# A change to a kernel

A Trainium2 kernel in Tile for eight cores. Each change is traced through the code before it is run; then its result is given, and at the end why.

## The inputs

From the reference program:

~~~python
D_MODEL = 1024
BATCH = 1
SEQ = 256
DEPTH = 2
N_MEM = 256
N_MIXERS = 2
N_CONV_LAYERS = (DEPTH + 1) // 2
N_NSA_LAYERS = DEPTH // 2
CONV_WIDTH = 3
NSA_HEADS = 16
NSA_HEAD_DIM = D_MODEL // NSA_HEADS
NSA_KV_GROUPS = 4
NSA_HPG = NSA_HEADS // NSA_KV_GROUPS
CMP_BLOCK = 32
CMP_STRIDE = 16
CMP_HIDDEN = 2 * NSA_HEAD_DIM
SEL_BLOCK = 64
SEL_TOPK = 16
SEL_FORCE = 1.0e4
WINDOW = 512
Q_BLOCK = 128
XATTN_HEADS = 4
XATTN_HEAD_DIM = 128
XATTN_WIDTH = XATTN_HEADS * XATTN_HEAD_DIM
MIX_WIDTH = D_MODEL + XATTN_WIDTH
CONV_IN_WIDTH = 3 * D_MODEL + XATTN_WIDTH
NSA_IN_WIDTH = (NSA_HEADS * NSA_HEAD_DIM + 6 * NSA_KV_GROUPS * NSA_HEAD_DIM
                + 3 * NSA_HEADS + XATTN_WIDTH)
FFN_HIDDEN = ((8 * D_MODEL + 3 * 256 - 1) // (3 * 256)) * 256
REL_BUCKETS = 32
REL_MAX_DIST = 128
RMS_EPS = 1e-6
NEG = -1e30
kernel_name = "hybrid_shortconv_nsa_interleaved"
_drawn_inputs = setup_float32
def setup_float32(seed: int = 0) -> dict:
    key = jax.random.key(0)
    ks = jax.random.split(key, 24)
    nrm = lambda k, shape, fan_in: jax.random.normal(k, shape, jnp.float32) * (fan_in ** -0.5)
    gain = lambda k, shape: 1.0 + 0.1 * jax.random.normal(k, shape, jnp.float32)
    return {
        "x": jax.random.normal(ks[0], (BATCH, SEQ, D_MODEL), jnp.float32),
        "mem": jax.random.normal(ks[1], (BATCH, N_MEM, D_MODEL), jnp.float32),
        "norm_mix_g": gain(ks[2], (DEPTH, D_MODEL)),
        "norm_mem_g": gain(ks[3], (DEPTH, D_MODEL)),
        "norm_ffn_g": gain(ks[4], (DEPTH, D_MODEL)),
        "norm_final_g": gain(ks[5], (D_MODEL,)),
        "w_in_conv": nrm(ks[6], (N_CONV_LAYERS, D_MODEL, CONV_IN_WIDTH), D_MODEL),
        "conv_w": nrm(ks[7], (N_CONV_LAYERS, CONV_WIDTH, D_MODEL), CONV_WIDTH),
        "w_in_nsa": nrm(ks[8], (N_NSA_LAYERS, D_MODEL, NSA_IN_WIDTH), D_MODEL),
        "cmp_pos_k": 0.1 * jax.random.normal(ks[9], (N_NSA_LAYERS, CMP_BLOCK, NSA_HEAD_DIM), jnp.float32),
        "cmp_w1_k": nrm(ks[10], (N_NSA_LAYERS, CMP_BLOCK * NSA_HEAD_DIM, CMP_HIDDEN), CMP_BLOCK * NSA_HEAD_DIM),
        "cmp_w2_k": nrm(ks[11], (N_NSA_LAYERS, CMP_HIDDEN, NSA_HEAD_DIM), CMP_HIDDEN),
        "cmp_pos_v": 0.1 * jax.random.normal(ks[12], (N_NSA_LAYERS, CMP_BLOCK, NSA_HEAD_DIM), jnp.float32),
        "cmp_w1_v": nrm(ks[13], (N_NSA_LAYERS, CMP_BLOCK * NSA_HEAD_DIM, CMP_HIDDEN), CMP_BLOCK * NSA_HEAD_DIM),
        "cmp_w2_v": nrm(ks[14], (N_NSA_LAYERS, CMP_HIDDEN, NSA_HEAD_DIM), CMP_HIDDEN),
        "rel_bias": 0.5 * jax.random.normal(ks[15], (REL_BUCKETS, NSA_HEADS), jnp.float32),
        "w_mem_kv": nrm(ks[16], (DEPTH, D_MODEL, 2 * XATTN_WIDTH), D_MODEL),
        "w_out": nrm(ks[17], (DEPTH, MIX_WIDTH, D_MODEL), MIX_WIDTH),
        "w_ffn_in": nrm(ks[18], (DEPTH, D_MODEL, 2 * FFN_HIDDEN), D_MODEL),
        "w_ffn_out": nrm(ks[19], (DEPTH, FFN_HIDDEN, D_MODEL), FFN_HIDDEN),
    }
def setup_float32(seed=0):
    import zlib
    import numpy as np
    out = dict(_drawn_inputs(seed))
    spreads = {}
    factors = {'norm_mem_g': 5.544,
     'cmp_pos_k': 64.0,
     'cmp_pos_v': 3.762,
     'cmp_w1_k': 4.014,
     'cmp_w2_k': 3.787,
     'rel_bias': 2.959}
    for name, (base, spread) in spreads.items():
        noise = np.random.default_rng([zlib.crc32(name.encode()), seed]).standard_normal(out[name].shape)
        drawn = base * np.exp(spread * noise) if base else spread * noise
        out[name] = __import__('jax').numpy.asarray(drawn.astype(out[name].dtype))
    for name, factor in factors.items():
        out[name] = (out[name] * factor).astype(out[name].dtype)
    return out
def setup_inputs():
    return {k: jnp.asarray(v).astype(jnp.bfloat16) for k, v in setup_float32(0).items()}
~~~

## The kernel

This version passes the check below.

~~~python
import math
import numpy as np
from concourse import mybir, bass
A = mybir.AluOpType
AF = mybir.ActivationFunctionType
bf = mybir.dt.bfloat16
f32 = mybir.dt.float32
NEG = -1e30
EPS = 1e-6
def input_shard_spec():
    return {}
def _onehots():
    n = np.arange(512)
    nf = np.maximum(n, 1).astype(np.float32)
    large = 16 + (np.log(nf / np.float32(16)) / np.float32(math.log(8)) * np.float32(16)).astype(np.int32)
    bucket = np.where(n < 16, n, np.minimum(large, 31))
    fwd = np.zeros((33, 512), np.float32)
    rev = np.zeros((33, 512), np.float32)
    for i in range(512):
        d = i - 256
        fwd[bucket[d] if d >= 0 else 32, i] = 1.0
        d = 255 - i
        rev[bucket[d] if d >= 0 else 32, i] = 1.0
    return np.concatenate([fwd, rev], axis=1)
def kernel(tc, ins, outs):
    nc = tc.nc
    out = outs[0]
    G = [list(range(8))]
    import ml_dtypes
    oh_dram = nc.inline_tensor(_onehots().astype(ml_dtypes.bfloat16))
    ud = nc.dram_tensor("u_rep", [2, 128, 512], bf)
    with tc.sbuf_pool(name="sb", bufs=1) as P, tc.sbuf_pool(name="wk", bufs=2) as W2, \
            tc.psum_pool(name="ps", bufs=5) as PS, tc.psum_pool(name="pt", bufs=2) as PT, \
            tc.psum_pool(name="pw", bufs=1) as PW:
        sb = lambda shape, dt, name: P.tile(shape, dt, name=name)
        wk = lambda shape, dt, name: W2.tile(shape, dt, name=name)
        bank = lambda: PS.tile([128, 512], f32, name="p")
        tbank = lambda: PT.tile([128, 8, 128], bf, name="t")
        mm = nc.tensor.matmul
        V, S, PL, SP = nc.vector, nc.scalar, nc.gpsimd, nc.sync
        ex = []
        for l in range(4):
            for hf in range(2):
                rcv = sb([128, 8, 128], bf, f"rcv{l}{hf}")
                hT = sb([128, 8, 128], bf, f"hT{l}{hf}")
                ssr = sb([128, 8, 1], f32, f"ssr{l}{hf}")
                snd = sb([128, 8, 128], bf, f"snd{l}{hf}")
                hb = sb([128, 128], bf, f"hb{l}{hf}")
                ssb = sb([128, 1], f32, f"ssb{l}{hf}")
                ex.append((rcv, hT, ssr, snd, hb, ssb))
        with tc.collective(replica_groups=G, shared_outs=[t[:] for e in ex for t in e[:3]],
                           shared_ins=[t[:] for e in ex for t in e[3:]], sems=24) as cc:
            kp = lambda ap: ap.rearrange("(k p) c -> p k c", p=128)
            def load(name, ap, shape):
                t = sb(shape, bf, name)
                SP.dma_start(out=t[:], in_=ap)
                return t
            x_sb = sb([128, 2, 1024], bf, "x_sb")
            mem_sb = sb([128, 2, 1024], bf, "mem_sb")
            for t, nm in ((mem_sb, "mem"), (x_sb, "x")):
                for hf in range(2):
                    SP.dma_start(out=t[:, hf, :], in_=ins[nm][0, hf * 128:(hf + 1) * 128, :])
            pid = SP.partition_id()
            pidp = PL.partition_id()
            one_ = sb([128, 1], f32, "one_")
            V.memset(one_[:], 1.0)
            S.activation(one_[:], one_[:], AF.Exp)
            grp = pid // 2
            ident = sb([128, 128], bf, "ident")
            PL.memset(ident[:], 1.0)
            PL.affine_select(out=ident[:], in_=ident[:], compare_op=A.is_equal, fill=0.0, base=0,
                             pattern=[[-1, 128]], channel_multiplier=1)
            mhalf = sb([128, 4], f32, "mhalf")
            PL.memset(mhalf[:], -0.5)
            PL.memset(mhalf[:, 3:4], -1.0)
            fsc = sb([128, 2], f32, "fsc")
            PL.memset(fsc[:, 0:1], 4.0)
            PL.memset(fsc[:, 1:2], 2.0)
            nsc = sb([128, 3], f32, "nsc")
            PL.memset(nsc[:, 0:1], 1.0)
            PL.memset(nsc[:, 1:2], 64.0)
            PL.memset(nsc[:, 2:3], 4.0)
            ones = sb([128, 1], bf, "ones")
            PL.memset(ones[:], 1.0)
            identf = sb([128, 128], f32, "identf")
            PL.tensor_copy(identf[:], ident[:])
            grows = sb([64, 128], bf, "grows")
            V.memset(grows[:], 0.0)
            vp = sb([128, 258], f32, "vp")
            PL.memset(vp[:, 0:2], 0.0)
            S.dma_start(out=grows[0:8, :], in_=ins["norm_mix_g"][0].rearrange("(k p) -> k p", p=128))
            S.dma_start(out=grows[8:24, :], in_=ins["norm_mem_g"].rearrange("l (k p) -> (l k) p", p=128))
            oh = sb([33, 1024], bf, "oh")
            PL.dma_start(out=oh[:], in_=oh_dram[:])
            tab = sb([33, 2], bf, "tab")
            V.memset(tab[:], NEG)
            PL.dma_start(out=tab[0:32, :], in_=ins["rel_bias"][:, bass.ds(pidp * 2, 2)])
            PL.dma_start(out=grows[24:27, :], in_=ins["conv_w"][0, :, bass.ds(pidp * 128, 128)])
            PL.dma_start(out=grows[27:29, :], in_=ins["norm_ffn_g"][:, bass.ds(pidp * 128, 128)])
            PL.dma_start(out=grows[29:30, :], in_=ins["norm_mix_g"][1:2, bass.ds(pidp * 128, 128)])
            PL.dma_start(out=grows[30:31, :], in_=ins["norm_final_g"][bass.ds(pidp * 128, 128)].unsqueeze(0))
            PL.dma_start(out=grows[32:48, :], in_=ins["cmp_pos_k"][0].rearrange("(j a) d -> j (a d)", a=2))
            PL.dma_start(out=grows[48:64, :], in_=ins["cmp_pos_v"][0].rearrange("(j a) d -> j (a d)", a=2))
            def load_wkv(l):
                t = sb([128, 8, 192], bf, f"wkv{l}")
                wm = kp(ins["w_mem_kv"][l])
                SP.dma_start(out=t[:, :, 0:128], in_=wm[:, :, bass.ds(grp * 128, 128)])
                SP.dma_start(out=t[:, :, 128:192], in_=wm[:, :, bass.ds(pid * 64 + 512, 64)])
                return t
            def load_wo(l):
                wt_ = load(f"wot{l}", ins["w_out"][l, bass.ds(pid * 128, 128), :], [128, 1024])
                wm_ = load(f"wom{l}", ins["w_out"][l, bass.ds(pid * 64 + 1024, 64), :], [64, 1024])
                return wt_, wm_
            def load_wi(l, gu):
                wf = kp(ins["w_ffn_in"][l])
                SP.dma_start(out=wfi[l][:, :, gu * 352:gu * 352 + 352], in_=wf[:, :, bass.ds(pid * 352 + 2816 * gu, 352)])
            def load_wfo(l):
                SP.dma_start(out=wfo[l][:, 0:2, :], in_=ins["w_ffn_out"][l, bass.ds(pid * 352, 256), :].rearrange("(k p) c -> p k c", p=128))
                SP.dma_start(out=wfo[l][0:96, 2, :], in_=ins["w_ffn_out"][l, bass.ds(pid * 352 + 256, 96), :])
            wns = kp(ins["w_in_nsa"][0])
            def load_wn_kv(ids):
                for i in ids:
                    dst = {0: 128, 1: 192, 2: 256, 4: 320, 3: 512, 5: 576}[i]
                    SP.dma_start(out=wn[:, :, dst:dst + 64], in_=wns[:, :, bass.ds(grp * 64 + 1024 + i * 256, 64)])
            def load_w1(i):
                nm = "kv"[i]
                SP.dma_start(out=w1[:, i], in_=ins[f"cmp_w1_{nm}"][0].rearrange("(j p) c -> p j c", p=128))
                for a in range(2):
                    SP.dma_start(out=w2[:, i, a, :], in_=ins[f"cmp_w2_{nm}"][0])
            def gate(ap):
                tc.keep_in_program_order(PL.memset(ap, 0.0))
            wcv = kp(ins["w_in_conv"][0])
            wkv = [load_wkv(0), None]
            wq0 = load("wq0", wcv[:, :, bass.ds(grp * 128 + 3072, 128)], [128, 8, 128])
            wB = sb([128, 3, 8, 128], bf, "wB")
            for i in (1, 2, 0):
                SP.dma_start(out=wB[:, i], in_=wcv[:, :, bass.ds(pid * 128 + i * 1024, 128)])
            wo = [load_wo(0), None]
            xcol = load("xcol", ins["x"][0, :, bass.ds(pid * 128, 128)].rearrange("(k p) c -> p k c", p=128), [128, 2, 128])
            wfi = [sb([128, 8, 704], bf, f"wfi{l}") for l in range(2)]
            wfo = [sb([128, 3, 1024], bf, f"wfo{l}") for l in range(2)]
            wn = sb([128, 8, 646], bf, "wn")
            wgate = sb([128, 8, 48], bf, "wgate")
            w1 = sb([128, 2, 16, 128], bf, "w1")
            w2 = sb([128, 2, 2, 64], bf, "w2")
            load_wi(0, 0)
            def loads_1():
                gate(wfi[0][0:1, 0, 352:353])
                load_wi(0, 1)
            def loads_2():
                gate(wfo[0][0:1, 0, 0:1])
                load_wfo(0)
            def loads_3():
                gate(wn[0:1, 0, 0:1])
                SP.dma_start(out=wn[:, :, 0:128], in_=wns[:, :, bass.ds(pid * 128, 128)])
                load_wn_kv((0, 1))
            def loads_4():
                gate(wn[0:1, 0, 256:257])
                load_wn_kv((2, 4, 3, 5))
                SP.dma_start(out=wn[:, :, 384:512], in_=wns[:, :, bass.ds(grp * 128 + 2608, 128)])
                SP.dma_start(out=wgate[:], in_=wns[:, :, 2560:2608])
            def loads_5():
                gate(w1[0:1, 0, 0, 0:1])
                load_w1(0)
            def loads_6():
                gate(w1[0:1, 1, 0, 0:1])
                load_w1(1)
            def loads_7():
                t = sb([128, 8, 192], bf, "wkv1")
                gate(t[0:1, 0, 0:1])
                wm = kp(ins["w_mem_kv"][1])
                SP.dma_start(out=t[:, :, 0:128], in_=wm[:, :, bass.ds(grp * 128, 128)])
                SP.dma_start(out=t[:, :, 128:192], in_=wm[:, :, bass.ds(pid * 64 + 512, 64)])
                wkv[1] = t
            def loads_8():
                gate(wfi[1][0:1, 0, 0:1])
                wo[1] = load_wo(1)
                load_wi(1, 0)
                load_wi(1, 1)
                load_wfo(1)
            loads = {1: loads_1, 2: loads_2, 3: loads_3, 5: loads_4, 7: loads_5, 8: loads_6, 9: loads_7, 11: loads_8}
            def sumsq(src, dst, use_act):
                junk = wk([128, 1024], bf, "junk")
                if use_act:
                    S.activation(junk[:], src, AF.Square, accum_out=dst)
                else:
                    V.tensor_tensor_reduce(out=junk[:], in0=src, in1=src, scale=1.0, scalar=0.0,
                                           op0=A.mult, op1=A.add, accum_out=dst)
            def rms2(ss, r):
                V.tensor_scalar(ss[:], ss[:], 1.0 / 1024, EPS, op0=A.mult, op1=A.add)
                PL.tensor_tensor(r[:], ss[:], mhalf[:, 0:2], op=A.pow)
            wp = PW.tile([128, 512], f32, name="wp")
            def warm(n):
                for _ in range(n):
                    tc.keep_in_program_order(mm(wp[:], lhsT=ident[:], rhs=mem_sb[:, 0, 0:512], start=True, stop=True))
            tg = tbank()
            nc.tensor.transpose(tg[:, 0, 0:64], grows[:], ident[0:64, 0:64])
            gT = sb([128, 32], f32, "gT")
            V.tensor_copy(gT[:], tg[:, 0, 0:32])
            posT = sb([128, 32], bf, "posT")
            S.copy(posT[:], tg[:, 0, 32:64])
            BT = [sb([128, 256], bf, f"BT{h}") for h in range(2)]
            Bc = sb([128, 2, 2, 16], f32, "Bc")
            PL.memset(Bc[:], NEG)
            vmask = sb([128, 1], f32, "vmask")
            PL.memset(vmask[:], 1.0)
            PL.affine_select(out=vmask[:], in_=vmask[:], compare_op=A.is_ge, fill=0.0, base=-31,
                             pattern=[[0, 1]], channel_multiplier=1)
            rm = sb([128, 2], f32, "rm")
            rx = sb([128, 2], f32, "rx")
            ssm = sb([128, 2], f32, "ssm")
            ssx = sb([128, 2], f32, "ssx")
            memT = sb([128, 8, 256], bf, "memT")
            hn0 = [sb([128, 8, 128], bf, f"hn0{hf}") for hf in range(2)]
            for hf in range(2):
                t = tbank()
                for k in range(8):
                    nc.tensor.transpose(t[:, k, :], mem_sb[:, hf, k * 128:(k + 1) * 128], ident[:])
                V.tensor_copy(memT[:, :, hf * 128:(hf + 1) * 128], t[:])
                sumsq(mem_sb[:, hf, :], ssm[:, hf:hf + 1], True)
            rms2(ssm, rm)
            for hf in range(2):
                t = tbank()
                for k in range(8):
                    nc.tensor.transpose(t[:, k, :], x_sb[:, hf, k * 128:(k + 1) * 128], ident[:])
                V.tensor_tensor(hn0[hf][:], t[:], gT[:, 0:8].unsqueeze(2).to_broadcast([128, 8, 128]), op=A.mult)
                sumsq(x_sb[:, hf, :], ssx[:, hf:hf + 1], True)
            rms2(ssx, rx)
            def xattn_kv(l):
                for k in range(8):
                    V.tensor_scalar(wkv[l][:, k, :], wkv[l][:, k, :], gT[:, 8 + 8 * l + k:9 + 8 * l + k], None, op0=A.mult)
                kT = sb([128, 2, 256], bf, f"xkT{l}")
                vN = sb([128, 2, 64], bf, f"xvN{l}")
                kn = wk([128, 2, 2, 128], bf, "kn")
                p = bank()
                for m in range(2):
                    for k in range(8):
                        mm(p[:, m * 192:m * 192 + 192], lhsT=memT[:, k, m * 128:(m + 1) * 128],
                           rhs=wkv[l][:, k, :], start=k == 0, stop=k == 7)
                    S.activation(kn[:, 0, m, :], p[:, m * 192:m * 192 + 128], AF.Copy, scale=rm[:, m:m + 1])
                    V.scalar_tensor_tensor(kn[:, 1, m, :], in0=p[:, m * 192:m * 192 + 128], scalar=rm[:, m:m + 1],
                                           in1=kn[:, 0, m, :], op0=A.mult, op1=A.subtract)
                    S.activation(vN[:, m, :], p[:, m * 192 + 128:m * 192 + 192], AF.Copy, scale=rm[:, m:m + 1])
                t = tbank()
                for i in range(2):
                    for m in range(2):
                        nc.tensor.transpose(t[:, i * 2 + m, :], kn[:, i, m, :], ident[:])
                V.tensor_copy(kT[:].rearrange("p a b -> p (a b)"), t[:, 0:4, :].rearrange("p a b -> p (a b)"))
                return kT, vN
            SC = 128 ** -0.5
            def xattn(qT, kv, dst, psc, nsc):
                kT, vN = kv
                p = bank()
                mm(p[:, 0:256], lhsT=qT[0], rhs=kT[:, 0, :], start=True, stop=False)
                mm(p[:, 0:256], lhsT=qT[0], rhs=kT[:, 1, :], start=False, stop=False)
                mm(p[:, 0:256], lhsT=qT[1], rhs=kT[:, 0, :], start=False, stop=True)
                m = wk([128, 1], f32, "xm")
                V.reduce_max(m[:], p[:, 0:256], axis=mybir.AxisListType.X)
                V.tensor_scalar(m[:], m[:], nsc, None, op0=A.mult)
                pr = wk([128, 256], bf, "xp")
                sm = wk([128, 1], f32, "xsum")
                S.activation(pr[:], p[:, 0:256], AF.Exp, bias=m[:], scale=psc, accum_out=sm[:])
                V.reciprocal(sm[:], sm[:])
                V.tensor_scalar(pr[:], pr[:], sm[:], None, op0=A.mult)
                yield
                t = tbank()
                for i in range(2):
                    nc.tensor.transpose(t[:, i, :], pr[:, i * 128:(i + 1) * 128], ident[:])
                pT = wk([128, 2, 128], bf, "xpT")
                V.tensor_copy(pT[:], t[:, 0:2, :])
                for i in range(2):
                    mm(p[0:64, 256:384], lhsT=vN[:, i, :], rhs=pT[:, i, :], start=i == 0, stop=i == 1)
                S.copy(dst, p[0:64, 256:384])
            sem_i = [0]
            def bcast(dst, src, **kw):
                sem = cc.sems[sem_i[0]]
                sem_i[0] += 1
                n = cc.remote_dma_broadcast_einops(dst[:], src[:], remote_sem=sem, **kw)
                cc.wait_inc(sem, n, acquire=[dst[:]])
                if sem_i[0] in loads:
                    loads[sem_i[0]]()
            hres = sb([128, 256], f32, "hres")
            hresg = sb([128, 256], f32, "hresg")
            GC = (27, 29, 28, 30)
            def send(l, hf, p0, p1):
                snd = ex[l * 2 + hf][3]
                S.copy(snd[:, 0:4, :].rearrange("p a b -> p (a b)"), p0[:])
                V.tensor_copy(snd[:, 4:8, :].rearrange("p a b -> p (a b)"), p1[:])
                bcast(ex[l * 2 + hf][0], snd, rearrange="R p S f -> S p R f")
            def reduce(l, hf):
                rcv, hT, ssr, snd, hb, ssb = ex[l * 2 + hf]
                p = bank()
                for j in range(8):
                    mm(p[:, 0:128], lhsT=ident[:], rhs=rcv[:, j, :], start=j == 0, stop=j == 7)
                hr = hres[:, hf * 128:(hf + 1) * 128]
                hrg = hresg[:, hf * 128:(hf + 1) * 128]
                V.scalar_tensor_tensor(hb[:], in0=p[:, 0:128], scalar=gT[:, GC[l]:GC[l] + 1], in1=hrg, op0=A.mult, op1=A.add)
                bcast(hT, hb, repeat="R p f -> S p R f")
                V.tensor_tensor(hr, p[:, 0:128], hr, op=A.add)
                sq = wk([128, 128], bf, "sq")
                S.activation(sq[:], hr, AF.Square)
                mm(p[:, 128:129], lhsT=sq[:], rhs=ones[:], start=True, stop=True)
                V.tensor_scalar(ssb[:], p[:, 128:129], 1.0 / 1024, EPS / 8, op0=A.mult, op1=A.add)
                bcast(ssr, ssb, repeat="R p f -> S p R f")
                if l < 3:
                    PL.tensor_scalar(hrg, hr, gT[:, GC[l + 1]:GC[l + 1] + 1], None, op0=A.mult)
            def rstat(l, hf, sc, ex_col, n):
                u = wk([128, 1], f32, "u")
                V.reduce_sum(u[:], ex[l * 2 + hf][2][:].rearrange("p a b -> p (a b)"), axis=mybir.AxisListType.X)
                r = wk([128, 3], f32, "r3")
                if sc is None:
                    PL.tensor_tensor(r[:, 0:1], u[:], mhalf[:, 0:1], op=A.pow)
                else:
                    u3 = wk([128, 3], f32, "u3")
                    V.tensor_scalar(u3[:, 0:n], sc, u[:], None, op0=A.mult)
                    PL.tensor_tensor(r[:, 0:n], u3[:, 0:n], mhalf[:, ex_col:ex_col + n], op=A.pow)
                return r
            def mix_out(l, hf, tok, mo, wo):
                ps = [bank(), bank()]
                for j in range(8):
                    mm(ps[j // 4][:, (j % 4) * 128:(j % 4 + 1) * 128], lhsT=wo[0][:, j * 128:(j + 1) * 128],
                       rhs=tok, start=j % 4 == 0, stop=False)
                for j in range(8):
                    mm(ps[j // 4][:, (j % 4) * 128:(j % 4 + 1) * 128], lhsT=wo[1][:, j * 128:(j + 1) * 128],
                       rhs=mo, start=False, stop=j % 4 == 3)
                send(l, hf, ps[0], ps[1])
            def ffn(l, hf, lay):
                wi, wo = wfi[lay], wfo[lay]
                hT = ex[(l - 1) * 2 + hf][1]
                pg, pu = bank(), bank()
                for k in range(8):
                    mm(pg[:, 0:352], lhsT=hT[:, k, :], rhs=wi[:, k, 0:352], start=k == 0, stop=k == 7)
                rh = rstat(l - 1, hf, fsc[:], 2, 2)
                for k in range(8):
                    mm(pu[:, 0:352], lhsT=hT[:, k, :], rhs=wi[:, k, 352:704], start=k == 0, stop=k == 7)
                th = wk([128, 352], f32, "th")
                S.activation(th[:], pg[:, 0:352], AF.Tanh, scale=rh[:, 0:1])
                V.scalar_tensor_tensor(th[:], in0=th[:], scalar=1.0, in1=pg[:, 0:352], op0=A.add, op1=A.mult)
                a = wk([128, 352], bf, "a")
                V.scalar_tensor_tensor(a[:], in0=th[:], scalar=rh[:, 1:2], in1=pu[:, 0:352], op0=A.mult, op1=A.mult)
                yield
                t = tbank()
                for i, n in ((0, 128), (1, 128), (2, 96)):
                    nc.tensor.transpose(t[0:n, i, :], a[:, i * 128:i * 128 + n], ident[:])
                aT = wk([128, 3, 128], bf, "aT")
                V.tensor_copy(aT[:, 0:2, :], t[:, 0:2, :])
                S.copy(aT[0:96, 2, :], t[0:96, 2, :])
                ps = [bank(), bank()]
                for j in range(8):
                    for i, n in ((0, 128), (1, 128), (2, 96)):
                        mm(ps[j // 4][:, (j % 4) * 128:(j % 4 + 1) * 128], lhsT=wo[0:n, i, j * 128:(j + 1) * 128],
                           rhs=aT[0:n, i, :], start=i == 0, stop=i == 2)
                send(l, hf, ps[0], ps[1])
                yield
                reduce(l, hf)
                yield
            tokT = sb([128, 256], bf, "tokT")
            qT0 = sb([128, 2, 256], bf, "qT0")
            moT = [sb([64, 256], bf, f"moT{l}") for l in range(2)]
            cw = gT[:, 24:27]
            kvs = [None, None]
            def conv(hf):
                sl = slice(hf * 128, (hf + 1) * 128)
                vsl = slice(2 + hf * 128, 2 + (hf + 1) * 128)
                p = bank()
                for i, wi in enumerate((1, 2, 0)):
                    for k in range(8):
                        mm(p[:, i * 128:(i + 1) * 128], lhsT=wB[:, wi, k, :], rhs=hn0[hf][:, k, :], start=k == 0, stop=k == 7)
                cS = wk([128, 128], f32, "cS")
                bS = wk([128, 128], f32, "bS")
                V.tensor_tensor(cS[:], p[:, 0:128], R2[:, sl], op=A.mult)
                V.tensor_tensor(vp[:, vsl], p[:, 128:256], cS[:], op=A.mult)
                V.tensor_tensor(bS[:], p[:, 256:384], R1[:, sl], op=A.mult)
                cv = wk([128, 128], f32, "cv")
                V.tensor_scalar(cv[:], vp[:, hf * 128:hf * 128 + 128], cw[:, 0:1], None, op0=A.mult)
                V.scalar_tensor_tensor(cv[:], in0=vp[:, hf * 128 + 1:hf * 128 + 129], scalar=cw[:, 1:2], in1=cv[:], op0=A.mult, op1=A.add)
                V.scalar_tensor_tensor(cv[:], in0=vp[:, vsl], scalar=cw[:, 2:3], in1=cv[:], op0=A.mult, op1=A.add)
                V.tensor_tensor(tokT[:, sl], cv[:], bS[:], op=A.mult)
            def bias_tables():
                for h in range(2):
                    p = bank()
                    mm(p[:], lhsT=tab[:, h:h + 1].to_broadcast([33, 128]), rhs=oh[:, 512:1024], start=True, stop=True)
                    u = wk([128, 512], bf, "urep")
                    S.copy(u[:], p[:])
                    SP.dma_start(out=ud[h], in_=u[:])
                    src = ud[h].rearrange("a b -> (a b)")[127:127 + 128 * 511].rearrange("(a b) -> a b", b=511)[:, 0:256]
                    SP.dma_start(out=BT[h][:], in_=src)
                p = bank()
                for hf in range(2):
                    for c in range(7 if hf == 0 else 15):
                        o = 256 + hf * 128 - (16 * c + 31)
                        mm(p[:, hf * 32 + c * 2:hf * 32 + c * 2 + 2], lhsT=oh[:, o:o + 128], rhs=tab[:], start=True, stop=True)
                for hf in range(2):
                    n = 7 if hf == 0 else 15
                    V.tensor_copy(Bc[:, hf, :, 0:n], p[:, hf * 32:hf * 32 + 2 * n].rearrange("p (c h) -> p h c", h=2))
            warm(8)
            bias_tables()
            kvs[0] = xattn_kv(0)
            warm(4)
            psc = sb([128, 2], f32, "psc")
            nsc_ = sb([128, 2], f32, "nsc_")
            V.tensor_scalar(psc[:], rx[:], SC, None, op0=A.mult)
            V.tensor_scalar(nsc_[:], rx[:], -SC, None, op0=A.mult)
            R1 = sb([128, 256], f32, "R1")
            R2 = sb([128, 256], f32, "R2")
            p = bank()
            for hf in range(2):
                mm(p[:, hf * 128:(hf + 1) * 128], lhsT=rx[:, hf:hf + 1].to_broadcast([128, 128]), rhs=identf[:], start=True, stop=True)
            S.copy(R1[:], p[:, 0:256])
            S.activation(R2[:], p[:, 0:256], AF.Square)
            p = bank()
            for hf in range(2):
                sl = slice(hf * 128, (hf + 1) * 128)
                for k in range(8):
                    mm(p[:, sl], lhsT=wq0[:, k, :], rhs=hn0[hf][:, k, :], start=k == 0, stop=k == 7)
                S.copy(qT0[:, 0, sl], p[:, sl])
                V.tensor_tensor(qT0[:, 1, sl], p[:, sl], qT0[:, 0, sl], op=A.subtract)
            t = tbank()
            for hf in range(2):
                nc.tensor.transpose(t[:, hf, :], xcol[:, hf, :], ident[:])
            xcT = t[:, 0:2, :].rearrange("p a b -> p (a b)")
            S.copy(hres[:], xcT)
            PL.tensor_scalar(hresg[:], hres[:], gT[:, 27:28], None, op0=A.mult)
            hcon = sb([128, 5], f32, "hcon")
            def pos_const():
                p = bank()
                for i in range(2):
                    for j in range(16):
                        mm(p[:, i:i + 1], lhsT=w1[:, i, j, :], rhs=posT[:, i * 16 + j:i * 16 + j + 1], start=j == 0, stop=j == 15)
                V.tensor_copy(hcon[:, 0:2], p[:, 0:2])
                V.tensor_scalar(hcon[:, 2:4], p[:, 0:2], 0.5, None, op0=A.mult)
                ht = wk([128, 1], f32, "ht")
                S.activation(ht[:], hcon[:, 2:3], AF.Tanh)
                V.scalar_tensor_tensor(hcon[:, 4:5], in0=ht[:], scalar=1.0, in1=hcon[:, 0:1], op0=A.add, op1=A.mult)
            qT = sb([128, 256], bf, "nqT")
            xqT = sb([128, 2, 256], bf, "nxqT")
            kvD = sb([128, 2, 258], bf, "kvD")
            K4 = sb([128, 256], bf, "K4")
            K5 = sb([128, 256], bf, "K5")
            vN = sb([128, 2, 2, 64], bf, "vN")
            PL.memset(kvD[:], 0.0)
            hmk = sb([128, 16], bf, "hmk")
            PL.memset(hmk[:], 0.0)
            hmv = sb([128, 2, 32], bf, "hmv")
            PL.memset(hmv[:], 0.0)
            kcBD = [sb([128, 32], bf, f"kcBD{i}") for i in range(2)]
            Vc = [sb([64, 128], bf, f"Vc{i}") for i in range(2)]
            Pc = [sb([128, 2, 32], bf, f"Pc{i}") for i in range(2)]
            for i in range(2):
                PL.memset(kcBD[i][:], 0.0)
                PL.memset(Vc[i][:], 0.0)
                PL.memset(Pc[i][:], 0.0)
            tok1 = sb([128, 256], bf, "tok1")
            def nsa(hf):
                sl = slice(hf * 128, (hf + 1) * 128)
                hT = ex[2 + hf][1]
                p0, p1 = bank(), bank()
                for k in range(8):
                    mm(p0[:, 0:384], lhsT=hT[:, k, :], rhs=wn[:, k, 0:384], start=k == 0, stop=k == 7)
                r = rstat(1, hf, nsc[:], 0, 3)
                for k in range(8):
                    mm(p1[:, 0:262], lhsT=hT[:, k, :], rhs=wn[:, k, 384:646], start=k == 0, stop=k == 7)
                r1 = r[:, 0:1]
                nA = wk([128, 7, 128], bf, "nA")
                V.tensor_scalar(nA[:, 1:3, :].rearrange("p a (d c) -> p a d c", d=2),
                                p0[:, 128:256].rearrange("p (a c) -> p a c", a=2).unsqueeze(2).to_broadcast([128, 2, 2, 64]),
                                r1, None, op0=A.mult)
                S.activation(nA[:, 0, :], p0[:, 0:128], AF.Copy, scale=r[:, 1:2])
                S.activation(nA[:, 3, :], p0[:, 256:384], AF.Copy, scale=r1)
                V.tensor_scalar(nA[:, 4, 0:64], p0[:, 320:384], r1, None, op0=A.mult)
                V.tensor_scalar(nA[:, 4, 64:128], p0[:, 256:320], r1, None, op0=A.mult)
                S.activation(nA[:, 5, :], p1[:, 0:128], AF.Copy, scale=r1)
                V.scalar_tensor_tensor(nA[:, 6, :], in0=p1[:, 0:128], scalar=r1, in1=nA[:, 5, :], op0=A.mult, op1=A.subtract)
                V.tensor_scalar(vN[:, hf].rearrange("p a b -> p (a b)"), p1[:, 128:256], r1, None, op0=A.mult)
                gth = wk([128, 6], f32, "gth")
                S.activation(gth[:], p1[:, 256:262], AF.Tanh, scale=r[:, 2:3])
                V.tensor_scalar(gth[:], gth[:], 0.5, 0.5, op0=A.mult, op1=A.add)
                if hf == 0:
                    V.tensor_scalar(gth[:, 0:2], gth[:, 0:2], vmask[:], None, op0=A.mult)
                yield
                t = tbank()
                for i in (1, 2, 0, 3, 4, 5, 6):
                    nc.tensor.transpose(t[:, i, :], nA[:, i, :], ident[:])
                c0 = 1 + hf * 128
                V.tensor_copy(kvD[0:64, :, c0:c0 + 128], t[0:64, 1:3, :])
                S.copy(kvD[64:128, :, c0 - 1:c0 + 127], t[64:128, 1:3, :])
                V.tensor_copy(qT[:, sl], t[:, 0, :])
                S.copy(K4[:, sl], t[:, 3, :])
                V.tensor_copy(K5[:, sl], t[:, 4, :])
                S.copy(xqT[:, :, sl], t[:, 5:7, :])
                yield
                b0, nb = (0, 7) if hf == 0 else (7, 8)
                nk = 128 * (hf + 1)
                pS = [bank(), bank()]
                for h in range(2):
                    hp = slice(h * 64, h * 64 + 64)
                    ks, kw = (K4, K5) if h == 0 else (K5, K4)
                    mm(pS[h][:, 0:nk], lhsT=qT[hp, sl], rhs=ks[hp, 0:nk], start=True, stop=True)
                    mm(pS[h][:, 256:256 + nk], lhsT=qT[hp, sl], rhs=kw[hp, 0:nk], start=True, stop=True)
                p = bank()
                for i in range(2):
                    for j in range(16):
                        st = 1 + 16 * b0 + 2 * j
                        mm(p[:, i * 8:i * 8 + nb], lhsT=w1[:, i, j, :],
                           rhs=kvD[:, i, st:st + 16 * (nb - 1) + 1:16], start=j == 0, stop=j == 15)
                mx = wk([128, 6], f32, "mx")
                sm = wk([128, 6], f32, "sm")
                L = wk([128, 2, 2, 256], f32, "L")
                Lc = wk([128, 2, 16], f32, "Lc")
                Pr = wk([128, 2, 2, 256], bf, "Pr")
                Pcx = wk([128, 2, 16], f32, "Pcx")
                for h in range(2):
                    for b in range(2):
                        ci = 2 + b * 2 + h
                        V.tensor_tensor_reduce(out=L[:, h, b, 0:nk], in0=pS[h][:, b * 256:b * 256 + nk], in1=BT[h][:, 256 - nk:256],
                                               scale=1.0, scalar=-3e38, op0=A.add, op1=A.max, accum_out=mx[:, ci:ci + 1])
                V.tensor_scalar(mx[:, 2:6], mx[:, 2:6], -1.0, None, op0=A.mult)
                hth = wk([128, 2, 8], f32, "hth")
                hx = wk([128, 2, 8], f32, "hx")
                for i in range(2):
                    S.activation(hth[:, i, 0:nb], p[:, i * 8:i * 8 + nb], AF.Tanh, bias=hcon[:, 2 + i:3 + i], scale=0.5)
                    V.tensor_scalar(hx[:, i, 0:nb], p[:, i * 8:i * 8 + nb], hcon[:, i:i + 1], None, op0=A.add)
                for h in range(2):
                    for b in range(2):
                        ci = 2 + b * 2 + h
                        S.activation(Pr[:, h, b, 0:nk], L[:, h, b, 0:nk], AF.Exp, bias=mx[:, ci:ci + 1], scale=1.0, accum_out=sm[:, ci:ci + 1])
                V.scalar_tensor_tensor(hth[:, 0, 0:nb], in0=hth[:, 0, 0:nb], scalar=1.0, in1=hx[:, 0, 0:nb], op0=A.add, op1=A.mult)
                V.tensor_scalar(hmk[:, b0:b0 + nb], hth[:, 0, 0:nb], hcon[:, 4:5], None, op0=A.subtract)
                V.scalar_tensor_tensor(hmv[:, :, b0:b0 + nb], in0=hth[:, 1, 0:nb].unsqueeze(1).to_broadcast([128, 2, nb]), scalar=1.0,
                                       in1=hx[:, 1, 0:nb].unsqueeze(1).to_broadcast([128, 2, nb]), op0=A.add, op1=A.mult)
                yield
                mm(p[:, 64:80], lhsT=w2[:, 0].rearrange("p a b -> p (a b)"), rhs=hmk[:], start=True, stop=True)
                mm(p[0:64, 128:256], lhsT=hmv[:].rearrange("p a b -> p (a b)"), rhs=w2[:, 1].rearrange("p a b -> p (a b)"), start=True, stop=True)
                V.tensor_scalar(kcBD[hf][0:64, 0:16], p[0:64, 64:80], 0.5, None, op0=A.mult)
                V.tensor_scalar(kcBD[hf][64:128, 16:32], p[64:128, 64:80], 0.5, None, op0=A.mult)
                S.mul(Vc[hf][0:16, 0:64], p[0:16, 128:192], 0.5)
                S.mul(Vc[hf][32:48, 64:128], p[32:48, 192:256], 0.5)
                xa = xattn((xqT[:, 0, sl], xqT[:, 1, sl]), kvs[1], moT[1][:, sl], SC, -SC)
                next(xa)
                yield
                mm(p[:, 96:128], lhsT=qT[:, sl], rhs=kcBD[hf][:], start=True, stop=True)
                for h in range(2):
                    V.tensor_tensor_reduce(out=Lc[:, h, :], in0=p[:, 96 + h * 16:112 + h * 16], in1=Bc[:, hf, h, :],
                                           scale=1.0, scalar=-3e38, op0=A.add, op1=A.max, accum_out=mx[:, h:h + 1])
                V.tensor_scalar(mx[:, 0:2], mx[:, 0:2], -1.0, None, op0=A.mult)
                for h in range(2):
                    S.activation(Pcx[:, h, :], Lc[:, h, :], AF.Exp, bias=mx[:, h:h + 1], scale=1.0, accum_out=sm[:, h:h + 1])
                V.reciprocal(sm[:], sm[:])
                V.tensor_tensor(sm[:], sm[:], gth[:], op=A.mult)
                for h in range(2):
                    V.tensor_scalar(Pc[hf][:, h, 0:16], Pcx[:, h, :], sm[:, h:h + 1], None, op0=A.mult)
                    for b in range(2):
                        ci = 2 + b * 2 + h
                        V.tensor_scalar(Pr[:, h, b, 0:nk], Pr[:, h, b, 0:nk], sm[:, ci:ci + 1], None, op0=A.mult)
                for _ in xa:
                    pass
                yield
                tC = tbank()
                nc.tensor.transpose(tC[0:64, 0, :], Pc[hf][:].rearrange("p a b -> p (a b)"), ident[:])
                PcT = wk([64, 128], bf, "PcT")
                S.copy(PcT[:], tC[0:64, 0, :])
                tP = tbank()
                nb2 = hf + 1
                for h in range(2):
                    for b in range(2):
                        for i in range(nb2):
                            nc.tensor.transpose(tP[:, (h * 2 + b) * nb2 + i, :], Pr[:, h, b, i * 128:(i + 1) * 128], ident[:])
                PrT = wk([128, 8, 128], bf, "PrT")
                hn = 2 * nb2
                V.tensor_copy(PrT[:, 0:hn, :], tP[:, 0:hn, :])
                S.copy(PrT[:, hn:2 * hn, :], tP[:, hn:2 * hn, :])
                yield
                pO = bank()
                mm(pO[:, 0:128], lhsT=Vc[hf][:], rhs=PcT[:], start=True, stop=False)
                for h in range(2):
                    for b in range(2):
                        for i in range(nb2):
                            mm(pO[h * 64:h * 64 + 64, 0:128], lhsT=vN[:, i, b, :], rhs=PrT[:, (h * 2 + b) * nb2 + i, :],
                               start=False, stop=b == 1 and i == nb2 - 1)
                V.tensor_copy(tok1[:, sl], pO[:, 0:128])
                yield
                mix_out(2, hf, tok1[:, sl], moT[1][:, sl], wo[1])
                yield
                reduce(2, hf)
                yield
            def final(hf):
                r = rstat(3, hf, None, 0, 1)
                hT = ex[6 + hf][1]
                t = tbank()
                for k in range(8):
                    nc.tensor.transpose(t[:, k, :], hT[:, k, :], ident[:])
                o = wk([128, 1024], bf, "junk")
                tf = t[:].rearrange("p a b -> p (a b)")
                V.tensor_scalar(o[:, 0:512], tf[:, 0:512], r[:, 0:1], None, op0=A.mult)
                S.activation(o[:, 512:1024], tf[:, 512:1024], AF.Copy, scale=r[:, 0:1])
                SP.dma_start(out=out[0, hf * 128:(hf + 1) * 128, :], in_=o[:])
            def half(hf):
                sl = slice(hf * 128, (hf + 1) * 128)
                yield from xattn((qT0[:, 0, sl], qT0[:, 1, sl]), kvs[0], moT[0][:, sl], psc[:, hf:hf + 1], nsc_[:, hf:hf + 1])
                yield
                conv(hf)
                yield
                mix_out(0, hf, tokT[:, sl], moT[0][:, sl], wo[0])
                yield
                reduce(0, hf)
                yield
                yield from ffn(1, hf, 0)
                yield from nsa(hf)
                yield from ffn(3, hf, 1)
                final(hf)
                yield
            gens = [half(0), half(1)]
            def run(s):
                for ch in s:
                    if next(gens[0 if ch == "A" else 1], 0) is None:
                        warm(3)
            run("ABABABABAB")
            run("AB")
            PL.tensor_copy(wn[:, :, 640:646].rearrange("p k (b h) -> p k b h", h=2),
                           wgate[:].rearrange("p k (b h) -> p k b h", h=16)[:, :, :, bass.ds(pidp * 2, 2)])
            run("ABAB")
            run("A")
            pos_const()
            kvs[1] = xattn_kv(1)
            run("B" + "AB" * 20)
~~~

## The check

Each version is built for the chip and then run in the instruction-level simulator with its race detector on. The run must end, and the outputs must be finite and agree with the reference within bounds. A version can fail by a data race, a semaphore race, a deadlock, NaN or inf, wrong values, a read of memory that it has not written, or a refusal by the build. The simulator fills memory that was never written with NaN and refuses most reads of bytes that still belong to an earlier tile. Tile gives a tile its slot at its first write; tiles of one tag take their slots in the order in which the code first writes them, while other ready work may be reordered; a deadlock over slots is found when the kernel is built.

## Change 1, to the kernel above

~~~diff
--- before.py
+++ after.py
@@ -62,6 +62,20 @@
                     SP.dma_start(out=t[:, hf, :], in_=ins[nm][0, hf * 128:(hf + 1) * 128, :])
             pid = SP.partition_id()
             pidp = PL.partition_id()
+            grows0 = sb([24, 128], bf, "grows0")
+            grows = sb([64, 128], bf, "grows")
+            V.memset(grows[:], 0.0)
+            oh = sb([33, 1024], bf, "oh")
+            tab = sb([33, 2], bf, "tab")
+            V.memset(tab[:], NEG)
+            PL.dma_start(out=grows[24:27, :], in_=ins["conv_w"][0, :, bass.ds(pidp * 128, 128)])
+            PL.dma_start(out=grows[27:29, :], in_=ins["norm_ffn_g"][:, bass.ds(pidp * 128, 128)])
+            PL.dma_start(out=grows[29:30, :], in_=ins["norm_mix_g"][1:2, bass.ds(pidp * 128, 128)])
+            PL.dma_start(out=grows[30:31, :], in_=ins["norm_final_g"][bass.ds(pidp * 128, 128)].unsqueeze(0))
+            PL.dma_start(out=tab[0:32, :], in_=ins["rel_bias"][:, bass.ds(pidp * 2, 2)])
+            PL.dma_start(out=oh[:], in_=oh_dram[:])
+            PL.dma_start(out=grows[32:48, :], in_=ins["cmp_pos_k"][0].rearrange("(j a) d -> j (a d)", a=2))
+            PL.dma_start(out=grows[48:64, :], in_=ins["cmp_pos_v"][0].rearrange("(j a) d -> j (a d)", a=2))
             one_ = sb([128, 1], f32, "one_")
             V.memset(one_[:], 1.0)
             S.activation(one_[:], one_[:], AF.Exp)
@@ -84,23 +98,10 @@
             PL.memset(ones[:], 1.0)
             identf = sb([128, 128], f32, "identf")
             PL.tensor_copy(identf[:], ident[:])
-            grows = sb([64, 128], bf, "grows")
-            V.memset(grows[:], 0.0)
             vp = sb([128, 258], f32, "vp")
             PL.memset(vp[:, 0:2], 0.0)
-            S.dma_start(out=grows[0:8, :], in_=ins["norm_mix_g"][0].rearrange("(k p) -> k p", p=128))
-            S.dma_start(out=grows[8:24, :], in_=ins["norm_mem_g"].rearrange("l (k p) -> (l k) p", p=128))
-            oh = sb([33, 1024], bf, "oh")
-            PL.dma_start(out=oh[:], in_=oh_dram[:])
-            tab = sb([33, 2], bf, "tab")
-            V.memset(tab[:], NEG)
-            PL.dma_start(out=tab[0:32, :], in_=ins["rel_bias"][:, bass.ds(pidp * 2, 2)])
-            PL.dma_start(out=grows[24:27, :], in_=ins["conv_w"][0, :, bass.ds(pidp * 128, 128)])
-            PL.dma_start(out=grows[27:29, :], in_=ins["norm_ffn_g"][:, bass.ds(pidp * 128, 128)])
-            PL.dma_start(out=grows[29:30, :], in_=ins["norm_mix_g"][1:2, bass.ds(pidp * 128, 128)])
-            PL.dma_start(out=grows[30:31, :], in_=ins["norm_final_g"][bass.ds(pidp * 128, 128)].unsqueeze(0))
-            PL.dma_start(out=grows[32:48, :], in_=ins["cmp_pos_k"][0].rearrange("(j a) d -> j (a d)", a=2))
-            PL.dma_start(out=grows[48:64, :], in_=ins["cmp_pos_v"][0].rearrange("(j a) d -> j (a d)", a=2))
+            S.dma_start(out=grows0[0:8, :], in_=ins["norm_mix_g"][0].rearrange("(k p) -> k p", p=128))
+            S.dma_start(out=grows0[8:24, :], in_=ins["norm_mem_g"].rearrange("l (k p) -> (l k) p", p=128))
             def load_wkv(l):
                 t = sb([128, 8, 192], bf, f"wkv{l}")
                 wm = kp(ins["w_mem_kv"][l])
@@ -194,11 +195,16 @@
                 for _ in range(n):
                     tc.keep_in_program_order(mm(wp[:], lhsT=ident[:], rhs=mem_sb[:, 0, 0:512], start=True, stop=True))
             tg = tbank()
-            nc.tensor.transpose(tg[:, 0, 0:64], grows[:], ident[0:64, 0:64])
+            nc.tensor.transpose(tg[:, 0, 0:24], grows0[:], ident[0:24, 0:24])
             gT = sb([128, 32], f32, "gT")
-            V.tensor_copy(gT[:], tg[:, 0, 0:32])
+            gT1 = sb([128, 8], f32, "gT1")
+            V.tensor_copy(gT[:, 0:24], tg[:, 0, 0:24])
             posT = sb([128, 32], bf, "posT")
-            S.copy(posT[:], tg[:, 0, 32:64])
+            def gains_late():
+                tg = tbank()
+                nc.tensor.transpose(tg[:, 0, 0:64], grows[:], ident[0:64, 0:64])
+                V.tensor_copy(gT1[:], tg[:, 0, 24:32])
+                S.copy(posT[:], tg[:, 0, 32:64])
             BT = [sb([128, 256], bf, f"BT{h}") for h in range(2)]
             Bc = sb([128, 2, 2, 16], f32, "Bc")
             PL.memset(Bc[:], NEG)
@@ -281,7 +287,7 @@
                     loads[sem_i[0]]()
             hres = sb([128, 256], f32, "hres")
             hresg = sb([128, 256], f32, "hresg")
-            GC = (27, 29, 28, 30)
+            GC = (3, 5, 4, 6)
             def send(l, hf, p0, p1):
                 snd = ex[l * 2 + hf][3]
                 S.copy(snd[:, 0:4, :].rearrange("p a b -> p (a b)"), p0[:])
@@ -294,7 +300,7 @@
                     mm(p[:, 0:128], lhsT=ident[:], rhs=rcv[:, j, :], start=j == 0, stop=j == 7)
                 hr = hres[:, hf * 128:(hf + 1) * 128]
                 hrg = hresg[:, hf * 128:(hf + 1) * 128]
-                V.scalar_tensor_tensor(hb[:], in0=p[:, 0:128], scalar=gT[:, GC[l]:GC[l] + 1], in1=hrg, op0=A.mult, op1=A.add)
+                V.scalar_tensor_tensor(hb[:], in0=p[:, 0:128], scalar=gT1[:, GC[l]:GC[l] + 1], in1=hrg, op0=A.mult, op1=A.add)
                 bcast(hT, hb, repeat="R p f -> S p R f")
                 V.tensor_tensor(hr, p[:, 0:128], hr, op=A.add)
                 sq = wk([128, 128], bf, "sq")
@@ -303,7 +309,7 @@
                 V.tensor_scalar(ssb[:], p[:, 128:129], 1.0 / 1024, EPS / 8, op0=A.mult, op1=A.add)
                 bcast(ssr, ssb, repeat="R p f -> S p R f")
                 if l < 3:
-                    PL.tensor_scalar(hrg, hr, gT[:, GC[l + 1]:GC[l + 1] + 1], None, op0=A.mult)
+                    PL.tensor_scalar(hrg, hr, gT1[:, GC[l + 1]:GC[l + 1] + 1], None, op0=A.mult)
             def rstat(l, hf, sc, ex_col, n):
                 u = wk([128, 1], f32, "u")
                 V.reduce_sum(u[:], ex[l * 2 + hf][2][:].rearrange("p a b -> p (a b)"), axis=mybir.AxisListType.X)
@@ -357,7 +363,7 @@
             tokT = sb([128, 256], bf, "tokT")
             qT0 = sb([128, 2, 256], bf, "qT0")
             moT = [sb([64, 256], bf, f"moT{l}") for l in range(2)]
-            cw = gT[:, 24:27]
+            cw = gT1[:, 0:3]
             kvs = [None, None]
             def conv(hf):
                 sl = slice(hf * 128, (hf + 1) * 128)
@@ -393,10 +399,9 @@
                 for hf in range(2):
                     n = 7 if hf == 0 else 15
                     V.tensor_copy(Bc[:, hf, :, 0:n], p[:, hf * 32:hf * 32 + 2 * n].rearrange("p (c h) -> p h c", h=2))
-            warm(8)
-            bias_tables()
+            warm(7)
             kvs[0] = xattn_kv(0)
-            warm(4)
+            gains_late()
             psc = sb([128, 2], f32, "psc")
             nsc_ = sb([128, 2], f32, "nsc_")
             V.tensor_scalar(psc[:], rx[:], SC, None, op0=A.mult)
@@ -420,7 +425,8 @@
                 nc.tensor.transpose(t[:, hf, :], xcol[:, hf, :], ident[:])
             xcT = t[:, 0:2, :].rearrange("p a b -> p (a b)")
             S.copy(hres[:], xcT)
-            PL.tensor_scalar(hresg[:], hres[:], gT[:, 27:28], None, op0=A.mult)
+            PL.tensor_scalar(hresg[:], hres[:], gT1[:, 3:4], None, op0=A.mult)
+            bias_tables()
             hcon = sb([128, 5], f32, "hcon")
             def pos_const():
                 p = bank()
@@ -612,14 +618,14 @@
             gens = [half(0), half(1)]
             def run(s):
                 for ch in s:
-                    if next(gens[0 if ch == "A" else 1], 0) is None:
-                        warm(3)
+                    next(gens[0 if ch == "A" else 1], 0)
             run("ABABABABAB")
             run("AB")
             PL.tensor_copy(wn[:, :, 640:646].rearrange("p k (b h) -> p k b h", h=2),
                            wgate[:].rearrange("p k (b h) -> p k b h", h=16)[:, :, :, bass.ds(pidp * 2, 2)])
             run("ABAB")
-            run("A")
+            run("ABABA")
             pos_const()
+            run("B")
             kvs[1] = xattn_kv(1)
-            run("B" + "AB" * 20)
+            run("AB" * 20)
~~~

### Trace

1. Hunks in order.
 - (a) A new tile `grows0` [24,128] appears. The allocations of `grows`, `oh` and `tab`, their memsets and the PL loads move ahead of `one_`.
 - (b) The old block goes. The two S loads now fill `grows0[0:8]` and `grows0[8:24]`.
 - (c) The early transpose is 24 wide, `gT[:, 0:24]` is written, and there is a new `gT1` [128,8]. `gains_late` transposes `grows` and writes `gT1` and `posT`.
 - (d) `GC` becomes (3, 5, 4, 6); `reduce`, `cw` and `hresg` read `gT1`.
 - (e) `warm(8)` becomes 7 and `warm(4)` goes; `bias_tables()` moves after `hresg`; `gains_late()` follows `xattn_kv(0)`.
 - (f) `run` loses `warm(3)`. `run("A")` becomes `run("ABABA")`, followed by `pos_const()`, `run("B")`, `xattn_kv(1)` and `run("AB" * 20)`.

2. Hunk (a): are all bytes of `grows` written? `V.memset(grows[:], 0.0)` covers 64 rows. The PL loads then replace rows 24-26, 27-28, 29, 30, 32-47 and 48-63, and rows 0-23 and 31 stay zero. The DMAs follow the memset in program order on overlapping bytes, so Tile orders them by its dependency tracking. `tab` has its memset of NEG before its rows 0:32 are loaded, so row 32 keeps NEG. `pidp` is set on the line just above. Nothing is left open here.

3. Hunk (b): `grows0` rows 0-7 and 8-23 make up all 24 rows, from the two S loads, both ahead of the transpose. Its partition extent is 24 and the identity slice is `ident[0:24, 0:24]`, so the output is [128,24] in `tg[:, 0, 0:24]`. The count of 2-byte output elements is even and contiguous, which is the form the Trainium skill's PSUM page gives as landing each transposed element at its own address.

4. Hunk (c): does anything still read `gT` columns 24-31, now unwritten? The readers are `gT[:, 0:8]` in `hn0`, and `gT[:, 8 + 8 * l + k:9 + 8 * l + k]`, whose last index is 8+8+7 = 23. The old readers at 24-30 are `cw`, `GC` and `hresg`, all renamed. No reader of 24-31 remains.

5. Hunk (d), column arithmetic: `gT1` column c holds `grows` row 24+c. `conv_w` is in rows 24-26, so `cw = gT1[:, 0:3]`. The FFN gains, rows 27 and 28, are columns 3 and 4; the second mix gain, row 29, is column 5; the final gain, row 30, is column 6. The old `GC` (27, 29, 28, 30) minus 24 is (3, 5, 4, 6). `hresg` uses 3, which was 27. `gains_late()` runs before `hresg` and before any `conv`. The scalars are f32 [128,1] operands in SBUF, as before.

6. Hunk (e): who reads `BT` and `Bc`? Only the score parts of `nsa`, far after `bias_tables()`. `posT` is read only in `pos_const`, after `gains_late`. Inside `bias_tables` the `p` is local, and the three banks it takes are evacuated by copies. Tag "t" has 2 slots: `gains_late` takes one, and both of its readers are traced at once, so it frees without waiting on later work.

7. Hunk (f): which segment does each `next` run? Segments of `half`, by yield:
 - 1: first part of `xattn`; 2: its end; 3: `conv`; 4: `mix_out`; 5: `reduce`.
 - 6: `ffn` up to `a`; 7: transposes and `send`; 8: `reduce`.
 - 9: `nsa` projections; 10: `nsa` transposes; 11: scores, compression and softmax; 12: second matmuls with `xattn(... kvs[1] ...)`.

 After "ABABABABAB" both stand at 5, after "AB" at 6, and after "ABAB" at 8.

8. Before the change, `run("A")` took A to 9, then `pos_const()` and `xattn_kv(1)` were emitted, and B reached 9 afterwards. Now `run("ABABA")` gives A 9, B 9, A 10, B 10, A 11. Does segment 11 need anything from `pos_const()`, which comes only after this string? It holds `S.activation(hth[:, i, 0:nb], ..., AF.Tanh, bias=hcon[:, 2 + i:3 + i], scale=0.5)`, then `V.tensor_scalar(hx[:, i, 0:nb], ..., hcon[:, i:i + 1], ...)` and `hcon[:, 4:5]` in the `hmk` line.

9. Who writes `hcon`? `hcon = sb([128, 5], f32, "hcon")` only names the tile. The writes are `V.tensor_copy(hcon[:, 0:2], ...)`, `V.tensor_scalar(hcon[:, 2:4], ...)` and the `hcon[:, 4:5]` line, all inside `pos_const()`. No memset exists. Could the scheduler move the write earlier? Dependencies come from program order: the read is traced first, so the later write is write-after-read and stays behind it. The reads of A's segment 11 therefore meet five columns that nothing has written. Recounting the yields of `ffn` (after `a`, after `send`, after `reduce`: three) on top of the five before it gives 8, so A 11 is indeed the compression segment.

10. Is `w1` ready for that segment? Counts of `bcast`: A4 1, B4 2, A5 3-4, B5 5-6, A7 7, B7 8. `loads_5` and `loads_6` fire at 7 and 8, before segment 11, so `w1` is written. `wkv[1]` is set at 9, within A8. `kvs[1]` is set before A 12, since `xattn_kv(1)` precedes `run("AB" * 20)`. So only `hcon` is early.

11. Banks: A 11 takes `pS` twice and `p`; `pos_const` takes one; B 11 takes three. The `pS` pair frees after its four reductions, `pos_const`'s bank after its copies, and only the two `p` banks stay held into `xattn_kv(1)`, leaving three of five. No cycle over slots appears. `wp` still has enough room, since fewer `warm` calls only remove matmuls.

12. Weighing: the gain split, column renumbering and moved tables hold. The fault is certain on every schedule: half A's segment 11 reads `hcon` before its first write. The Tanh bias or `hx` add is met first, ahead of any NaN carried onward, so the forecast is a read of memory never written. A builder that refuses such a read, or finds that the tile has no slot yet, is the less likely form of the same fault.

Verdict before the run: it reads memory that it has not written, or goes out of bounds (chance of passing: 3 in 100).

### Result

The version read memory that it had not written, or went out of bounds.

~~~text
concourse.bass_interp.WorkerFailure: Worker process crashed during simulation: 1 (exit code 1), 2 (exit code 1), 3 (exit code 1), 4 (exit code 1), 5 (exit code 1), 6 (exit code 1), 7 (exit code 1), 8 (exit code 1)
Worker 1 raised RuntimeError: Attempt to read data for sbuf tensor hcon_437 (id: 115) accessed memory that's uninitialized
(The other workers' errors are in this exception's `raised`, and on stderr.)
~~~

## Trying a fix

Steps 8 and 9 of the trace found this: worker 1's message names `hcon_437`, the tile that half A's segment 11 reads. A repair must trace `pos_const()` before A 11; directly after B 10 keeps most of the delay. B 11 already comes after it.

~~~diff
--- before.py
+++ after.py
@@ -625,7 +625,7 @@
                            wgate[:].rearrange("p k (b h) -> p k b h", h=16)[:, :, :, bass.ds(pidp * 2, 2)])
             run("ABAB")
-            run("ABABA")
+            run("ABAB")
             pos_const()
-            run("B")
+            run("AB")
             kvs[1] = xattn_kv(1)
             run("AB" * 20)
~~~

All five columns of `hcon` now precede both segments 11, and `w1` and `posT` precede `pos_const()`. `kvs[1]` is still set before A 12. Of the five banks, the two compression banks stay held and `xattn_kv(1)` needs one, so slots suffice; at segment 12 each half adds one. The renumbered gains and moved tables were traced as sound. What remains is a fault that the early stop hid, such as a race, which looks unlikely. Chance of passing: 90 in 100.

The patched version passed the check.

The pass confirms that `hcon` has a writer ahead of both segments 11 and that the banks suffice; the patched version was not run on a chip. The patch cures the fault. It gives up only the place of `pos_const()` after A 11. Between A 10 and B 10 would also serve by the code, since `w1` is loaded from B 7 on. The gain split and the moved tables were not tested alone.

## Why change 1 failed

The deciding rule is Tile's dependency tracking: dependencies follow the order in which accesses are traced, so a write traced after a read waits behind it and cannot supply it. The original protected these lines with `run("A")`, which stopped at A 9 before `pos_const()`.

A chip's result would be harmed by the code's own order: leftover SBUF bytes would enter `hmk` and `hmv` columns 0 to 6, which half B uses too. No chip was run.

The trace in hindsight. Steps 7 to 9 decided it, and they hold: the yield counts, the reach of `run("ABABA")` and the writers of `hcon`. Step 10 also holds, with broadcasts 7 and 8 firing `loads_5` and `loads_6`. Step 12's open doubt, a builder refusal instead of a read, is settled: the message came from simulation. The patched version touches only the `run` strings around `pos_const()` and passed, so the split, renumbered and moved parts of steps 2 to 6 showed no fault together under this check.

To carry over. When a change moves a setup call among the steps of interleaved generators, count each generator's yields to see which segment runs before the call, and check that no such segment needs a value that the call writes.
